# Per-layer chunk schedules for the Strassen-style FFN, with a narrow first chunk in the opening FFN, a later first normalisation, and one common order for the last down projection

A Trainium2 kernel in Tile, reviewed for correctness before it was run.

## The reference

~~~python
import math
import jax, jax.numpy as jnp
from jax import lax
import numpy as np
D_MODEL = 1024
BATCH = 1
SEQ = 512
DEPTH = 2
FOX_HEADS = 8
FOX_HEAD_DIM = 64
DIFF_HEADS = 4
DIFF_HEAD_DIM = 64
DIFF_V_DIM = 2 * DIFF_HEAD_DIM
FOX_WIDTH = FOX_HEADS * FOX_HEAD_DIM
DIFF_WIDTH = DIFF_HEADS * DIFF_V_DIM
MIX_WIDTH = FOX_WIDTH + DIFF_WIDTH
D_FF = 2816
Q_BLOCK = 128
ROPE_THETA = 10000.0
NORM_EPS = 1e-5
FFN_RES_WEIGHT = 0.5
IN_SPLITS = [FOX_WIDTH, FOX_WIDTH, FOX_WIDTH, FOX_HEADS,
             2 * DIFF_HEADS * DIFF_HEAD_DIM, 2 * DIFF_HEADS * DIFF_HEAD_DIM, DIFF_WIDTH]
IN_COLS = int(sum(IN_SPLITS))
IN_OFFSETS = [int(v) for v in np.cumsum(IN_SPLITS)[:-1]]
kernel_name = "hymba_fox_diffattn_macaron"
def _rmsnorm(x, gain):
    x32 = x.astype(jnp.float32)
    y = x32 * lax.rsqrt(jnp.mean(x32 * x32, axis=-1, keepdims=True) + NORM_EPS)
    return (y * gain.astype(jnp.float32)).astype(x.dtype)
def _swiglu(h, w_gate_up, w_down):
    g, u = jnp.split(h @ w_gate_up, 2, axis=-1)
    return (jax.nn.silu(g) * u) @ w_down
def _rope_tables(seq, dim):
    inv_freq = 1.0 / (ROPE_THETA ** (jnp.arange(0, dim, 2, dtype=jnp.float32) / dim))
    pos = jnp.arange(seq, dtype=jnp.float32)
    freqs = pos[:, None] * inv_freq[None, :]
    emb = jnp.concatenate([freqs, freqs], axis=-1)
    return jnp.cos(emb), jnp.sin(emb)
def _apply_rope(t, cos, sin):
    t32 = t.astype(jnp.float32)
    t1, t2 = jnp.split(t32, 2, axis=-1)
    rot = jnp.concatenate([-t2, t1], axis=-1)
    return (t32 * cos + rot * sin).astype(t.dtype)
def _causal_block_attention(q_f, k_f, v_f, cum_f, q_d, k_d, v_d, lam):
    B, Hf, S, Df = q_f.shape
    Hd, Dh = q_d.shape[1], q_d.shape[-1]
    Dv = v_d.shape[-1]
    nb = S // Q_BLOCK
    qf_blk = jnp.moveaxis(q_f.reshape(B, Hf, nb, Q_BLOCK, Df), 2, 0)
    cf_blk = jnp.moveaxis(cum_f.reshape(B, Hf, nb, Q_BLOCK), 2, 0)
    qd_blk = jnp.moveaxis(q_d.reshape(B, Hd, 2, nb, Q_BLOCK, Dh), 3, 0)
    k_pos = jnp.arange(S)
    scale_f = Df ** -0.5
    scale_d = Dh ** -0.5
    def one_block(args):
        qf, cf, qd, blk = args
        q_pos = blk * Q_BLOCK + jnp.arange(Q_BLOCK)
        causal = k_pos[None, :] <= q_pos[:, None]
        s_f = jnp.einsum('bhqd,bhkd->bhqk', qf, k_f).astype(jnp.float32) * scale_f
        s_f = s_f + cf[..., :, None] - cum_f[..., None, :]
        s_f = jnp.where(causal, s_f, -jnp.inf)
        p_f = jax.nn.softmax(s_f, axis=-1)
        o_f = jnp.einsum('bhqk,bhkd->bhqd', p_f.astype(v_f.dtype), v_f)
        s_d = jnp.einsum('bhcqd,bhckd->bhcqk', qd, k_d).astype(jnp.float32) * scale_d
        s_d = jnp.where(causal, s_d, -jnp.inf)
        p_d = jax.nn.softmax(s_d, axis=-1)
        a_d = p_d[:, :, 0] - lam * p_d[:, :, 1]
        o_d = jnp.einsum('bhqk,bhkd->bhqd', a_d.astype(v_d.dtype), v_d)
        return o_f, o_d
    o_f, o_d = lax.map(one_block, (qf_blk, cf_blk, qd_blk, jnp.arange(nb)))
    o_f = jnp.moveaxis(o_f, 0, 2).reshape(B, Hf, S, Df)
    o_d = jnp.moveaxis(o_d, 0, 2).reshape(B, Hd, S, Dv)
    return o_f, o_d
def _hybrid_mixer(h, w_in, forget_bias, lq1, lk1, lq2, lk2, subln, w_out, lambda_init):
    B, S, _ = h.shape
    proj = h @ w_in
    fq, fk, fv, ff, dq, dk, dv = jnp.split(proj, IN_OFFSETS, axis=-1)
    to_heads_f = lambda t: t.reshape(B, S, FOX_HEADS, FOX_HEAD_DIM).transpose(0, 2, 1, 3)
    q_f, k_f, v_f = to_heads_f(fq), to_heads_f(fk), to_heads_f(fv)
    log_f = jax.nn.log_sigmoid((ff + forget_bias).astype(jnp.float32))
    cum_f = jnp.cumsum(log_f.transpose(0, 2, 1), axis=-1)
    to_heads_d = lambda t: t.reshape(B, S, DIFF_HEADS, 2, DIFF_HEAD_DIM).transpose(0, 2, 3, 1, 4)
    cos, sin = _rope_tables(S, DIFF_HEAD_DIM)
    q_d = _apply_rope(to_heads_d(dq), cos, sin)
    k_d = _apply_rope(to_heads_d(dk), cos, sin)
    v_d = dv.reshape(B, S, DIFF_HEADS, DIFF_V_DIM).transpose(0, 2, 1, 3)
    lam = (jnp.exp(jnp.sum(lq1.astype(jnp.float32) * lk1.astype(jnp.float32)))
           - jnp.exp(jnp.sum(lq2.astype(jnp.float32) * lk2.astype(jnp.float32)))
           + lambda_init)
    o_f, o_d = _causal_block_attention(q_f, k_f, v_f, cum_f, q_d, k_d, v_d, lam)
    o_d = _rmsnorm(o_d, subln) * (1.0 - lambda_init)
    o_f = o_f.transpose(0, 2, 1, 3).reshape(B, S, FOX_WIDTH)
    o_d = o_d.transpose(0, 2, 1, 3).reshape(B, S, DIFF_WIDTH)
    return jnp.concatenate([o_f, o_d], axis=-1) @ w_out
def setup_inputs(seed: int = 0) -> dict:
    key = jax.random.key(seed)
    ks = jax.random.split(key, 20)
    nrm = lambda k, shape, fan_in: jax.random.normal(k, shape, jnp.float32) * fan_in ** -0.5
    gain = lambda k, shape: 1.0 + 0.02 * jax.random.normal(k, shape, jnp.float32)
    return {
        "x": jax.random.normal(ks[0], (BATCH, SEQ, D_MODEL), jnp.float32),
        "ffn1_norm": gain(ks[1], (DEPTH, D_MODEL)),
        "ffn1_w_gate_up": nrm(ks[2], (DEPTH, D_MODEL, 2 * D_FF), D_MODEL),
        "ffn1_w_down": nrm(ks[3], (DEPTH, D_FF, D_MODEL), D_FF),
        "mix_norm": gain(ks[4], (DEPTH, D_MODEL)),
        "w_in": nrm(ks[5], (DEPTH, D_MODEL, IN_COLS), D_MODEL),
        "forget_bias": jax.random.uniform(ks[6], (DEPTH, FOX_HEADS), jnp.float32, 1.0, 4.0),
        "lambda_q1": 0.1 * jax.random.normal(ks[7], (DEPTH, DIFF_HEAD_DIM), jnp.float32),
        "lambda_k1": 0.1 * jax.random.normal(ks[8], (DEPTH, DIFF_HEAD_DIM), jnp.float32),
        "lambda_q2": 0.1 * jax.random.normal(ks[9], (DEPTH, DIFF_HEAD_DIM), jnp.float32),
        "lambda_k2": 0.1 * jax.random.normal(ks[10], (DEPTH, DIFF_HEAD_DIM), jnp.float32),
        "diff_subln": gain(ks[11], (DEPTH, DIFF_V_DIM)),
        "w_out": nrm(ks[12], (DEPTH, MIX_WIDTH, D_MODEL), MIX_WIDTH),
        "ffn2_norm": gain(ks[13], (DEPTH, D_MODEL)),
        "ffn2_w_gate_up": nrm(ks[14], (DEPTH, D_MODEL, 2 * D_FF), D_MODEL),
        "ffn2_w_down": nrm(ks[15], (DEPTH, D_FF, D_MODEL), D_FF),
        "final_norm": gain(ks[16], (D_MODEL,)),
    }
def reference(x, ffn1_norm, ffn1_w_gate_up, ffn1_w_down, mix_norm, w_in, forget_bias,
              lambda_q1, lambda_k1, lambda_q2, lambda_k2, diff_subln, w_out,
              ffn2_norm, ffn2_w_gate_up, ffn2_w_down, final_norm):
    for layer in range(DEPTH):
        lambda_init = 0.8 - 0.6 * math.exp(-0.3 * layer)
        x = x + FFN_RES_WEIGHT * _swiglu(_rmsnorm(x, ffn1_norm[layer]),
                                         ffn1_w_gate_up[layer], ffn1_w_down[layer])
        x = x + _hybrid_mixer(_rmsnorm(x, mix_norm[layer]), w_in[layer], forget_bias[layer],
                              lambda_q1[layer], lambda_k1[layer], lambda_q2[layer],
                              lambda_k2[layer], diff_subln[layer], w_out[layer], lambda_init)
        x = x + FFN_RES_WEIGHT * _swiglu(_rmsnorm(x, ffn2_norm[layer]),
                                         ffn2_w_gate_up[layer], ffn2_w_down[layer])
    return _rmsnorm(x, final_norm)
_drawn_inputs = setup_inputs
def setup_inputs(seed=0):
    import zlib
    import numpy as np
    out = dict(_drawn_inputs(seed))
    spreads = {}
    factors = {'ffn1_norm': 4.097,
     'lambda_q2': 4.713,
     'diff_subln': 16.326,
     'ffn2_norm': 5.817,
     'final_norm': 8.139,
     'mix_norm': 2.762}
    for name, (base, spread) in spreads.items():
        noise = np.random.default_rng([zlib.crc32(name.encode()), seed]).standard_normal(out[name].shape)
        drawn = base * np.exp(spread * noise) if base else spread * noise
        out[name] = __import__('jax').numpy.asarray(drawn.astype(out[name].dtype))
    for name, factor in factors.items():
        out[name] = (out[name] * factor).astype(out[name].dtype)
    return out
~~~

## The kernel before

This version passed the check below.

Parts that the change does not touch are left out, as marked.

~~~python
import math
from contextlib import ExitStack
import concourse.bass as bass
import concourse.tile as tile
from concourse import mybir
from concourse._compat import with_exitstack
F32 = mybir.dt.float32
F32R = mybir.dt.float32r
BF16 = mybir.dt.bfloat16
AF = mybir.ActivationFunctionType
ALU = mybir.AluOpType
AX = mybir.AxisListType
P = 128
S = 512
D = 1024
KT = D // P
KP = KT // 2
FF = 2816
DEPTH = 2
FOX_H = 8
DIFF_H = 4
NB = S // P
EPS = 1e-5
WARM = 18
V_BANKS = "aaab"
LAG = 1
LEAD = 70
TARGET = [128, 238, 290, 344, 393, 490, 497, 522, 525, 552, 560, 590, 604, 616]
CHUNKS = (512, 512, 256, 512, 512, 512)
COL0 = [sum(CHUNKS[:i]) for i in range(len(CHUNKS))]
BLOCKS = ("11", "12", "21", "22")
B11, B21, B22, T1, T2, T3, T4 = range(7)
XFORM = {"1": B11, "2": B21, "3": B22, "4": T4, "5": T1, "6": T2, "7": T3}
STEADY = "1562734"
FIRST = "1256374"
FINAL = "1265734"
def rf(t):
    return t.bitcast(F32)
@with_exitstack
def trunk(ctx, tc, xT, x, gains, gain_row, w_gu, w_dn, w_in, w_ff, w_out, fbias, lams, subln, consts, rope, out):
    nc = tc.nc
    act, dve, pool, pe, sp = nc.scalar, nc.vector, nc.gpsimd, nc.tensor, nc.sync
    const = ctx.enter_context(tc.tile_pool(name="const", bufs=1))
    sb = ctx.enter_context(tc.tile_pool(name="sb", bufs=1))
    sm = ctx.enter_context(tc.tile_pool(name="sm", bufs=4))
    ps = ctx.enter_context(tc.tile_pool(name="ps", bufs=1, space=bass.MemoryType.PSUM))
    dram = ctx.enter_context(tc.tile_pool(name="dram", bufs=2, space=bass.MemoryType.DRAM))
    turn = {}
    def nxt(key, n):
        i = turn.get(key, 0)
        turn[key] = i + 1
        return i % n
    def psum(tag, name=None):
        return ps.tile([P, S], F32, tag=tag, name=name or f"ps_{tag}", bufs=3 if tag == "a" else 5)
    def home(tag, shape, dt, name):
        return sb.tile(shape, dt, tag=tag, name=name, bufs=1)
    def t_tile(shape, dt, name, i=None):
        return home(f"t{nxt('t', 6) if i is None else i}", shape, dt, name)
    step = [1024]
    def split(src, hi, lo):
        act.copy(out=hi, in_=src)
        dve.tensor_tensor(out=lo, in0=src, in1=rf(hi), op=ALU.subtract)
        return hi, lo
    def split_w(src, hi, lo):
        w = min(step[0], src.shape[-1])
        for o in range(0, src.shape[-1], w):
            split(src[:, o:o + w], hi[:, o:o + w], lo[:, o:o + w])
# ... lines 68 to 71 left out
    def raw_tile(tag, cols, src):
        t = home(tag, [P, 1024], F32, "raw")
        w = min(step[0], cols)
        for o in range(0, cols, w):
            sp.dma_start(out=t[:, o:o + w], in_=src[:, o:o + w])
        return t[:, :cols]
    RING = ("G4", "G3", "G2", "G0", "G1")
    MIX = ("G1", "G2", "G0")
    stream = []
    busy = set()
    def forms(order, groups, cols, where, ring0):
        raw = {}
        keys = [(f, h) for f in order for h in range(groups)]
        if order == FIRST:
            keys[:2 * groups] = [(f, h) for h in range(groups) for f in order[:2]]
        seen = set()
        last = {"11": ("2", "6"), "12": ("3",), "22": ("4",), "5": ("5", "6"), "7": ("7",)}
        def get(b, h, must=True):
            if (b, h) in raw:
                return raw[b, h]
            tag = where(b, h)[0]
            if tag in busy:
                assert not must, (tag, b, h)
                return None
            busy.add(tag)
            if b in "57":
                one, two = {"5": ("21", "22"), "7": ("11", "21")}[b]
                t = raw_tile(tag, cols, where(one, h)[1])
                pool.dma_start(out=t, in_=where(two, h)[1], accum_op=ALU.add)
            else:
                t = raw_tile(tag, cols, where(b, h)[1])
            raw[b, h] = t
            return t
        uses = {"1": "11", "2": "12", "5": "5", "6": "5", "3": "12", "7": "7", "4": "22"}
        def make(f, h, tag):
            src = get(uses[f], h)
            if f == "6":
                src = get("11", h)
                dve.tensor_tensor(out=src, in0=get("5", h), in1=src, op=ALU.add)
            w = split_w(src, *ring_tile(tag, cols))
            seen.add((f, h))
            if f in "26" and ("2", h) in seen and ("6", h) in seen:
                dve.tensor_tensor(out=raw["12", h], in0=raw["12", h], in1=raw["11", h], op=ALU.add)
            for b, fs in last.items():
                if f in fs and all((g, h) in seen for g in fs):
                    busy.discard(where(b, h)[0])
            return w
        i = ring0
        for f, h in keys:
            tag = RING[i % 5]
            i += 1
            stream.append((tag, 9 if f in "57" else 6, lambda f=f, h=h: get(uses[f], h, False),
                           lambda f=f, h=h, tag=tag: make(f, h, tag)))
        return i
    def gu_units(n, c, order, i):
        groups = 2 if CHUNKS[c] == 512 else 1
        base = sum(8 if w == 512 else 4 for w in CHUNKS[:c])
        tags = {("11", 0): "R0", ("11", 1): "R1", ("7", 0): "R2", ("22", 0): "V0", ("7", 1): "V1",
                ("22", 1): "V2", ("12", 0): "V3", ("12", 1): "V4", ("5", 0): "s0", ("5", 1): "s1"}
        return forms(order, groups, 1024, lambda b, h: (
            tags.get((b, h)), w_gu[n, base + BLOCKS.index(b) * groups + h] if b in BLOCKS else None), i)
    def dn_units(n, c, order, i):
        cols = CHUNKS[c] // 256 * 512
        base = sum(CHUNKS[:c]) // 256 * 4 * 512
        tags = {"11": "s2", "7": "R2", "22": "V0", "12": "V3", "5": "s0"}
        def where(b, h):
            src = None
            if b in BLOCKS:
                o = base + BLOCKS.index(b) * cols
                src = w_dn[n, o * P:(o + cols) * P].rearrange("(p s) -> p s", p=P)
            return tags.get(b), src
        return forms(order, 1, cols, where, i)
    def plain(src, raw_tag, tag):
        got = []
        def need():
            if not got and raw_tag not in busy:
                busy.add(raw_tag)
                got.append(raw_tile(raw_tag, 1024, src))
        def make():
            need()
            busy.discard(raw_tag)
            if tag is None:
                w = xt_[len_x.pop(0)]
                return split(got[0], w[:, 0:1024], w[:, 1024:2048])
            return split(got[0], *ring_tile(tag, 1024))
        return tag, 3, need, make
    NCH = len(CHUNKS)
    PARTS = [("u", 0)]
    for c in range(1, NCH):
        PARTS += [("u", c), ("d", c - 1)]
    PARTS.append(("d", NCH - 1))
    def part_order(kind, c):
        if kind == "u":
            return FIRST if c == 0 else STEADY
        return FINAL if c == NCH - 1 else STEADY
    xt_ = [None] * KP
    len_x = list(range(KP)) * DEPTH
    OUT_K = (4, 5, 6, 7, 0, 1, 2)
    for n in range(2 * DEPTH):
        l = n // 2
        if n % 2 == 1:
            for i in range(24 + len(OUT_K)):
                k = OUT_K[i - 24] if i >= 24 else None
                tag = MIX[i % 3] if i < 24 else None if k >= 4 else MIX[(i - 28) % 3]
                stream.append(plain(w_in[l, i] if i < 24 else w_out[l, k], f"R{(i + 1) % 3}", tag))
        r = 0
        for kind, c in PARTS:
            r = (gu_units if kind == "u" else dn_units)(n, c, part_order(kind, c), r)
    ready, running = [], []
    pos = [0]
    live = set()
    now = [None]
    def ensure(n):
        while len(ready) < n and pos[0] < len(stream):
            tag, _, _, make = stream[pos[0]]
            if tag in live:
                return
            pos[0] += 1
            if tag is not None:
                live.add(tag)
            ready.append((tag, make()))
            for i, (_, early, need, _) in enumerate(stream[pos[0]:pos[0] + 9]):
                if i < early and running:
                    need()
    def next_w(ahead=4, keep=False):
        live.discard(now[0])
        ensure(1 + ahead)
        tag, w = ready.pop(0)
        now[0] = None if keep else tag
        return w
    gains_sb = const.tile([P, 7, KT], F32, name="gains_sb")
    ngains = const.tile([P, 7, KT], F32, name="ngains")
    warm_in = const.tile([P, 5], BF16, name="warm_in")
    pool.memset(warm_in, 0.0)
    zero = const.tile([P, 1], F32, name="zero")
# ... lines 207 to 210 left out
    for i in range(WARM):
        pe.matmul(warm_ps[0:1, :], warm_in[:, 0:1], warm_in[:, 0:1].broadcast_to([P, S]), start=True, stop=True)
    ident = const.tile([P, P], F32, name="ident")
    identb = const.tile([P, P], BF16, name="identb")
    maskw = const.tile([P, S], BF16, name="maskw")
    maskb = maskw[:, S - P:S]
    ones = const.tile([P, P], F32R, name="ones")
    eps_t = const.tile([P, 1], F32, name="eps_t")
    subln_sb = const.tile([P, DEPTH], F32, name="subln_sb")
    fb_sb = const.tile([P, DEPTH, NB, FOX_H], F32, name="fb_sb")
    pt3 = [const.tile([P, 256], F32R, name=f"pt3_{j}") for j in range(2)]
    xs = [const.tile([P, D], F32, name=f"x{t}") for t in range(NB)]
# ... lines 223 to 235 left out
    def refine(y, v, t):
# ... lines 237 to 239 left out
        dve.tensor_tensor(out=y, in0=y, in1=t, op=ALU.mult)
    norm = {}
    def squares(half):
        if "ss" not in norm:
            norm["ss"] = sm.tile([P, NB], F32, tag="ss", name="ss", bufs=2)
        for t in (2 * half, 2 * half + 1):
            sq = home("s2", [P, 1024], F32, "sq")
            act.activation(out=sq, in_=xs[t], func=AF.Square, accum_out=norm["ss"][:, t:t + 1])
    def rms(ss=None):
        st = sm.tile([P, 4, NB], F32, tag="nst", name="nst", bufs=2)
        v, t, rc, nr = [st[:, i] for i in range(4)]
        dve.tensor_scalar(out=v, in0=norm.pop("ss") if ss is None else ss, scalar1=1.0 / D, scalar2=EPS,
                          op0=ALU.mult, op1=ALU.add)
        act.activation(out=rc, in_=v, func=AF.Sqrt)
        dve.reciprocal(out=rc, in_=rc)
        refine(rc, v, t)
        dve.tensor_scalar(out=nr, in0=rc, scalar1=-1.0, scalar2=None, op0=ALU.mult)
        norm["rc"], norm["nr"] = rc, nr
    def turn_x(half, kp, tag=None):
        p = psum(tag or "ab"[nxt("turn", 2)], "ps_t")
# ... lines 260 to 278 left out
    def form_tiles(i, name):
        return home(f"XA{i}", [P, 2, 4, 256], F32R, name), home(f"XB{i}", [P, 2, 3, 256], F32R, name)
    def form(xf, f, ts):
        t, i = (xf[0], f) if f < 4 else (xf[1], f - 4)
        return t[:, 0, i, ts], t[:, 1, i, ts]
    def form_split(t, ws, i0, i1):
        split(ws, t[:, 0, i0:i1], t[:, 1, i0:i1])
    def prep_forms(n, half, kp, src=None):
        src = turn_x(half, kp) if src is None else src
        g = [gains_sb[:, n, 2 * kp + e:2 * kp + e + 1] for e in range(2)]
        ng = ngains[:, n, 2 * kp:2 * kp + 1]
        if half == 0:
            b = bt[kp] = t_tile([P, 2, 256], F32, "bt", kp)
            for e in range(2):
                act.activation(out=b[:, e], in_=src[:, e], func=AF.Copy, scale=g[e])
            xt_[kp] = form_tiles(kp, f"xf{kp}")
            form_split(xt_[kp][0], b, 0, 2)
            return
        b = bt.pop(kp)
        w = home(f"w{kp % 2}", [P, 5, 256], F32, "ws")
        act.activation(out=w[:, 0], in_=src[:, 1], func=AF.Copy, scale=g[1])
# ... lines 300 to 307 left out
    def mm3(p, lhs, rhs, start, stop, again=False):
# ... lines 309 to 311 left out
        pe.matmul(p, ll, rh, start=False, stop=stop, skip_group_check=again)
    def product(q, h, per, cols, xf, pp, p_done):
        f = XFORM[q]
        start, again = q in "125", q in "6743"
        kps = len(xf)
        wh, wl = next_w()
        for p in range(2):
            ts = slice(p * P, (p + 1) * P)
            for i in range(per):
                kp = h * per + i
                sl = slice(i * cols, (i + 1) * cols)
                mm3(pp[p][:, 0:cols], form(xf[kp], f, ts), (wh[:, sl], wl[:, sl]),
                    start and kp == 0, kp == kps - 1, again)
            if (h + 1) * per == kps:
                p_done(q, p)
    def banks(tag, name):
        return [psum(tag, name) for p in range(2)]
    def gate_up(c, order, after):
        cols = CHUNKS[c]
        units = 2 if cols == 512 else 1
        own = {}
        r = (4 + 4 * c) % 6
        spots = {nm: [(r + 2 * i + p) % 6 for p in range(2)] for i, nm in enumerate(("p1", "p5", "u2"))}
        tl = {nm: [None, None] for nm in spots}
        hs = [[None, None], [None, None]]
        pa = banks("b", "ps_c")
        def keep(nm, p, src):
            t = tl[nm][p] = t_tile([P, S], F32, nm, spots[nm][p])
            act.copy(out=t[:, 0:cols], in_=src[:, 0:cols])
        def done(q, p):
            rc, nr = norm["rc"], norm["nr"]
            t1, t2 = p, 2 + p
            cs = slice(0, cols)
            def w(nm):
                return tl[nm][p][:, cs]
            if q == "1":
                keep("p1", p, pa[p])
            elif q == "5":
                keep("p5", p, own["c"][p])
            elif q == "6":
                keep("u2", p, pa[p])
            elif q == "2":
                dve.tensor_tensor(out=w("p1"), in0=own["b"][p][:, cs], in1=w("p1"), op=ALU.add)
                act.activation(out=w("p1"), in_=w("p1"), func=AF.Silu, scale=rc[:, t1:t1 + 1])
            elif q == "7":
                dve.tensor_tensor(out=w("p5"), in0=pa[p][:, cs], in1=w("p5"), op=ALU.add)
            elif q == "3":
                dve.tensor_tensor(out=w("u2"), in0=own["c"][p][:, cs], in1=w("u2"), op=ALU.add)
                norm["mark"] = act.activation(out=w("u2"), in_=w("u2"), func=AF.Silu, scale=rc[:, t2:t2 + 1])
            if q == "4":
                dve.scalar_tensor_tensor(out=w("p1"), in0=pa[p][:, cs], scalar=nr[:, t1:t1 + 1], in1=w("p1"),
                                         op0=ALU.mult, op1=ALU.mult)
                hs[0][p] = w("p1")
            if q == ("3" if order.index("3") > order.index("7") else "7"):
                dve.scalar_tensor_tensor(out=w("p5"), in0=w("p5"), scalar=nr[:, t2:t2 + 1], in1=w("u2"),
                                         op0=ALU.mult, op1=ALU.mult)
                hs[1][p] = w("p5")
        keys = [(q, h) for q in order for h in range(units)]
        if order == FIRST:
            keys[:2 * units] = [(q, h) for h in range(units) for q in order[:2]]
        for i, (q, h) in enumerate(keys):
            if q == "2":
                pp = own["b"] = own.get("b") or banks("b", "ps_2")
            elif q in "53":
                pp = own["c"] = own.get("c") or banks("a", "ps_5")
            else:
                pp = pa
            product(q, h, KP // units, cols, list(xt_), pp, done)
            for f in after.pop(i, ()):
                f()
        assert not after
        return hs
    def turn_h(c, hs, where, yf):
        out_ = []
        for kp in range(CHUNKS[c] // 256):
            def one(kp=kp):
                pj = [psum("ab"[j], "ps_t") for j in range(2)]
                for j in range(2):
                    for e in range(2):
                        for p in range(2):
                            o = (2 * kp + e) * P
                            pe.transpose(pj[j][:, e * 256 + p * P:e * 256 + (p + 1) * P], hs[j][p][:, o:o + P], ident)
                s1, s2 = [p.rearrange("p (e s) -> p e s", e=2) for p in pj]
                b = home(f"b{kp}", [P, 2, 256], F32, "hb")
# ... lines 396 to 400 left out
                rest(w, b[:, 1])
                if where[kp][0] == "X":
                    f = form_tiles(where[kp][1], "hf")
                    parts = [(f[1], w[:, 2:5], 0, 3), (f[0], w[:, 0:2], 2, 4)]
                else:
                    t = home(where[kp], [P, 2, 7, 256], F32R, "hf")
                    f = t, t[:, :, 4:7]
                    parts = [(t, w, 2, 7)]
                yf.append(f)
                form_split(f[0], b, 0, 2)
                for p in parts:
                    form_split(*p)
            out_.append(one)
        return out_
    def down(c, order, after, yf, x_done):
        pa, own = banks("b", "ps_c"), {}
        kps = CHUNKS[c] // 256
        def upd(t, half, src, scale):
            xc = xs[t][:, half * S:(half + 1) * S]
            dve.scalar_tensor_tensor(out=xc, in0=src, scalar=scale, in1=xc, op0=ALU.mult, op1=ALU.add)
        def done(q, p):
            t1, t2 = p, 2 + p
            if q == "1":
                upd(t1, 0, pa[p], 0.5)
            elif q == "5":
                upd(t2, 1, own["c"][p], -0.5)
            elif q == "6":
                upd(t2, 0, pa[p], 0.5)
            elif q == "2":
                upd(t1, 0, own["b"][p], 0.5)
            elif q == "7":
                upd(t2, 1, pa[p], -0.5)
            elif q == "3":
                upd(t2, 0, own["c"][p], 0.5)
            else:
                upd(t1, 1, pa[p], -0.5)
        for i, q in enumerate(order):
            if q == "2":
                pp = own["b"] = banks("b", "ps_2")
            elif q in "53":
                pp = own["c"] = own.get("c") or banks("a", "ps_5")
            else:
                pp = pa
            product(q, 0, kps, S, yf, pp, done)
            for f in after.pop(i, ()):
                f()
            x_done(q)
    def ffn(pieces, x_done):
        hs, yf = {}, {}
        def turned(c):
            yf[c] = []
            fs = turn_h(c, hs.pop(c), (("X", 2), ("X", 3)) if c == NCH - 1 else ("y0", "y1"), yf[c])
            return {1 + i: [f] for i, f in enumerate(fs)}
        for kind, c in PARTS:
            order = part_order(kind, c)
            if kind == "u":
                hs[c] = gate_up(c, order, pieces if c == 0 else turned(c - 1))
            else:
                after = turned(NCH - 1) if c == NCH - 2 else {}
                down(c, order, after, yf.pop(c), x_done if c == NCH - 1 else lambda q: None)
    side = {}
    LENT = ("s0", "s1", "s2", "V0", "V1", "V2", "V3", "V4")
    def mixer_loads(l):
        rt = home("V4", [P, 2, S], F32, "rope")
        lt = t_tile([P, 7, 64], F32, "lt")
        tri_f = home("V1", [P, S], F32, "tri_f")
        side.update(rope=rt, lt=lt, tri_f=tri_f)
        with tc.issue_after(norm["mark"].ins):
            act.dma_start(out=rt, in_=rope)
            act.dma_start(out=lt[:, 0:4], in_=lams[l:l + 1].partition_broadcast(P))
            act.dma_start(out=lt[:, 6], in_=w_ff[l])
            act.dma_start(out=tri_f, in_=consts[:, 2 * P:2 * P + S])
    def mixer(l, n_next, mid):
# ... lines 474 to 476 left out
        for k in range(KT):
            xk, o = xt_[k // 2], (k % 2) * S
            xg.append((xk[:, o:o + S], xk[:, 2 * S + o:3 * S + o]))
        rope_t = [side["rope"][:, i] for i in range(2)]
        lt, tri_f = side["lt"], side["tri_f"]
# ... lines 482 to 484 left out
        PR = {3: 0, 2: 512, 1: 896, 0: 1152}
# ... lines 486 to 500 left out
        ls = sm.tile([P, 2], F32, tag="ls", name="ls", bufs=1)
        dve.tensor_reduce(out=ls, in_=lp, axis=AX.X, op=ALU.add)
        nlam = sm.tile([P, 1], F32, tag="nlam", name="nlam", bufs=1)
        sub_s = sm.tile([P, 1], F32, tag="sub_s", name="sub_s", bufs=1)
        dve.tensor_scalar(out=sub_s, in0=subln_sb[:, l:l + 1], scalar1=1.0 - lam_init, scalar2=None, op0=ALU.mult)
        HH = 2 * FOX_H
        wfs = sm.tile([P, KT, HH], F32R, tag="wfs", name="wfs", bufs=1)
# ... lines 508 to 511 left out
        def finish_norm():
            p = psum("b")
            pe.matmul(p, rf(ones), nrm.pop("dg"), start=True, stop=True)
            rb = nrm["rb"] = bb[0]
            act.copy(out=rb, in_=p)
            for i in range(2):
                dve.tensor_tensor(out=rope_t[i], in0=rope_t[i], in1=rb, op=ALU.mult)
            exl = sm.tile([P, 2], F32, tag="exl", name="exl", bufs=1)
# ... lines 520 to 522 left out
        def diag():
            dg = t_tile([P, S], F32, "dg")
            for b in range(NB):
                db, r = dg[:, b * P:(b + 1) * P], norm["rc"][:, b:b + 1]
                if b < 2:
                    dve.tensor_scalar(out=db, in0=ident, scalar1=r, scalar2=None, op0=ALU.mult)
# ... lines 529 to 547 left out
        def diff_v():
            rc = norm["rc"]
            yield from v_mm()
            pv = nrm.pop("pv")
            for t in range(NB):
                vh, vl = y_pair(t)
                act.activation(out=vh, in_=pv[t], func=AF.Copy, scale=rc[:, t:t + 1])
                dve.scalar_tensor_tensor(out=vl, in0=pv[t], scalar=rc[:, t:t + 1], in1=rf(vh),
                                         op0=ALU.mult, op1=ALU.subtract)
                vd.append((vh, vl))
        def fox_v():
            rc = norm["rc"]
            yield from v_mm()
            pv = nrm.pop("pv")
            for t in range(NB):
                v = home(f"V{t}", [P, 2 * S], F32R, f"vf{t}")
                v4 = v.rearrange("p (j c d) -> p j c d", c=4, d=64)
                ps4 = pv[t].rearrange("p (j c d) -> p j c d", c=2, d=64)
                act.activation(out=v4[:, :, 0::3, :], in_=ps4, func=AF.Copy, scale=rc[:, t:t + 1])
                for c in range(2):
                    dve.scalar_tensor_tensor(out=v4[:, :, 1 + c, :], in0=ps4[:, :, c, :], scalar=rc[:, t:t + 1],
                                             in1=rf(v4[:, :, 3 * c, :]), op0=ALU.mult, op1=ALU.subtract)
                vf.append(v)
        cum_d = dram.tile([FOX_H, S], F32, name="cum_d")
        def gates():
# ... lines 573 to 581 left out
            NZ = NB * FOX_H
# ... lines 583 to 616 left out
        SCALE = -0.125
# ... lines 618 to 638 left out
        def evict(name, c, p, res):
# ... lines 640 to 653 left out
            else:
                res[1] = split_k(t, res[1])
        def proj(name, first=False):
            res, wait = [], []
            for c in range(2):
                wh, wl = next_w(2 if name != ("f", 3) else 1 - c)
                p = psum("a")
                for k in range(KT):
                    sl = slice(k * P, (k + 1) * P)
                    mm3(p, (wh[:, sl], wl[:, sl]), xg[k], k == 0, k == KT - 1)
                    if wait and k == 3:
                        finish_norm()
                        evict(*wait.pop())
                    yield 3
                if first and c == 0:
                    nrm["dg"] = diag()
                    wait.append((name, c, p, res))
                else:
                    evict(name, c, p, res)
# ... lines 673 to 686 left out
        def softmax_step(u, qb):
            kind, h = units[u]
            n = (qb + 1) * P
            st = sm.tile([P, 6], F32, tag="st", name="st", bufs=6)
# ... lines 691 to 795 left out
        def diff_norm():
            v_d = dram.tile([DIFF_H, S], F32, name="v_d")
            ms_d = dram.tile([DIFF_H, S], F32, name="ms_d")
# ... lines 799 to 816 left out
        GROUPS = [(t, c) for t in range(2) for c in range(2)]
        def take_wo(k):
            if k not in wo:
                wo[k] = next_w(0, keep=True)
            return wo[k]
        def out_mm(p, g, half, k, first, last):
            (t, c), (wh, wl) = g, wo[k]
            ts = slice((2 * half + t) * P, (2 * half + t + 1) * P)
# ... lines 825 to 849 left out
        def out_rest():
# ... lines 851 to 856 left out
            for g in GROUPS:
                out_mm(po1[g], g, 0, 3, False, True)
                out_add(po1[g], g, 0)
            GR2 = [(t, c) for c in range(2) for t in range(2)]
            po2 = {g: psum("a" if i < 3 else "b") for i, g in enumerate(GR2)}
            for k in (4, 5, 6, 7):
                for g in GR2:
                    out_mm(po2[g], g, 1, k, k == 4, False)
            for kp in range(KP):
                prep_forms(n_next, 0, kp)
            squares(0)
            for k in (3, 1):
# ... lines 869 to 879 left out
        def filler():
# ... lines 881 to 896 left out
            yield from out_early()
        head = proj(("d", 0), first=True)
        for _ in range(KT // 2):
            next(head)
# ... lines 901 to 911 left out
        target = [LEAD] + TARGET
        for s in range(4 * len(units) + 5 + LAG):
            u, i = divmod(s, 4)
            def pace(j):
                a = target[min(u, len(target) - 1)]
                b = target[min(u + 1, len(target) - 1)]
                fill_to(a + (b - a) * (3 * i + j) / 12)
            now, later[:] = list(later[:1]), later[1:]
            v, kb = divmod(s - 4 - LAG, 4)
            if 0 <= v < len(units):
                trans_step(v, kb)
            pace(1)
            if u < len(units):
                softmax_step(u, i)
            pace(2)
            for f in now:
                f()
            v, kb = divmod(s - 5 - LAG, 4)
            if 0 <= v < len(units):
                pv_step(v, kb)
            pace(3)
        while later:
            later.pop(0)()
        run(fill)
        out_rest()
    last_ = {}
    def tail(q):
        gr, st = last_.get("gr"), last_.get("st")
        def cols(c):
            return slice(c * S, (c + 1) * S)
# ... lines 942 to 966 left out
            pool.tensor_tensor(out=xs[t][:, cols(c)], in0=xs[t][:, cols(c)], in1=gr[:, cols(c)], op=ALU.mult)
        if q == "1":
            gr = last_["gr"] = home("XA0", [P, D], F32, "gr")
            sp.dma_start(out=gr, in_=gain_row.partition_broadcast(P))
            last_["st"] = sm.tile([P, 5, NB], F32, tag="fst", name="fst", bufs=1)
            with tc.issue_after(norm["mark"].ins):
                act.activation(out=zero, in_=zero, func=AF.Sqrt)
            eps_z = last_["eps"] = sm.tile([P, 1], F32, tag="nlam", name="eps_z", bufs=1)
            dve.tensor_scalar(out=eps_z, in0=zero, scalar1=EPS, scalar2=None, op0=ALU.add)
        elif q == "6":
            for t in (0, 1):
                early_half(t, 0)
        elif q == "7":
            for t in (2, 3):
                early_half(t, 1)
        elif q == "3":
            for t in (2, 3):
                sq(t, 0)
            finish(2, 1)
        elif q == "4":
            for t in (0, 1):
                sq(t, 1)
            finish(0, 0)
    held = []
    def to_next(prep, first, q):
        if q == "1":
            opened.clear()
            first()
        elif q == "6":
            for kp in (0, 1):
                prep(0, kp, None)
        elif q == "3":
            held[:] = [turn_x(1, 2, "a"), turn_x(1, 3, "b")]
        elif q == "4":
            for kp in (0, 1):
                prep(1, kp, turn_x(1, kp, "b"))
    def rest_of(prep):
        s1 = [turn_x(0, kp, "a") for kp in (2, 3)]
        for kp in (2, 3):
            prep(0, kp, s1[kp - 2])
    def second_rest(prep):
        for kp in (2, 3):
            prep(1, kp, held.pop(0))
    def sums():
        squares(0)
        squares(1)
        rms()
    xf = home("y0", [P, KP, 2, S], F32, "xin")
    def load_xt(half, kp):
        hs = slice(half * 256, half * 256 + 256)
        sp.dma_start(out=xf[:, kp, :, hs], in_=xT[:, kp, :, hs])
    pool.tensor_scalar(out=ngains, in0=gains_sb, scalar1=-1.0, scalar2=None, op0=ALU.mult)
    load_xt(0, 0)
    step[0] = 512
    ensure(1)
    load_xt(0, 1)
    ensure(2)
    step[0] = 1024
    for kp in (0, 1):
        prep_forms(0, 0, kp, xf[:, kp, :, 0:256])
    load_xt(0, 2)
    load_xt(0, 3)
    ensure(4)
    for kp in (2, 3):
        prep_forms(0, 0, kp, xf[:, kp, :, 0:256])
    for kp in range(KP):
        load_xt(1, kp)
    first_consts()
    running.append(True)
    def first_forms(kps):
        for kp in kps:
            prep_forms(0, 1, kp, xf[:, kp, :, 256:512])
    def first_rms():
        acc = t_tile([P, S], F32, "acc", 5)
        for k in range(KT):
            src = xf[:, k // 2, k % 2, :]
            sq = acc if k == 0 else home(f"b{k % 2}", [P, S], F32, "sq")
            act.activation(out=sq, in_=src, func=AF.Square)
            if k:
                dve.tensor_tensor(out=acc, in0=acc, in1=sq, op=ALU.add)
        p = psum("a")
        for b in range(NB):
            pe.matmul(p[:, b:b + 1], acc[:, b * P:(b + 1) * P], rf(ones[:, 0:1]), start=True, stop=True)
        rms(p[:, 0:NB])
    def load_x():
        for t in range(NB):
            sp.dma_start(out=xs[t], in_=x[t * P:(t + 1) * P, :])
    pieces = {0: [lambda: first_forms((0, 1))], 1: [lambda: first_forms((2, 3)), first_rms], 6: [load_x]}
    for l in range(DEPTH):
        n = 3 * l + 1
        plain_ = lambda half, kp, src, n=n: prep_plain(n, half, kp, src)
        forms_ = lambda half, kp, src, n=n: prep_forms(n + 1, half, kp, src)
        nforms_ = lambda half, kp, src, n=n: prep_forms(n + 2, half, kp, src)
        ffn(pieces, lambda q, l=l: to_next(plain_, lambda: mixer_loads(l), q))
        second_rest(plain_)
        def mid():
            rest_of(plain_)
            sums()
        mixer(l, n + 1, mid)
        pieces = {0: [lambda: [forms_(1, kp, None) for kp in (0, 1)]],
                  1: [lambda: [forms_(1, kp, None) for kp in (2, 3)], lambda: squares(1), rms]}
        if l < DEPTH - 1:
            ffn(pieces, lambda q: to_next(nforms_, lambda: None, q))
            pieces = {0: [lambda f=nforms_: rest_of(f)], 1: [lambda f=nforms_: second_rest(f), sums]}
        else:
            ffn(pieces, tail)
def _consts(np):
    c = np.zeros((P, P + 640), np.float32)
    i = np.arange(P)
    c[i, i] = 1.0
    c[:, P:2 * P] = np.where(i[None, :] <= i[:, None], 0.0, 1e30)
    c[:, 2 * P:2 * P + S] = (np.arange(S)[None, :] >= i[:, None]).astype(np.float32)
    inv = (1.0 / (np.float32(10000.0) ** (np.arange(0, 64, 2, dtype=np.float32) / np.float32(64)))).astype(np.float32)
    fr = (np.arange(S, dtype=np.float32)[:, None] * inv[None, :]).astype(np.float32)
    cos, sin = np.cos(fr).T.astype(np.float32), np.sin(fr).T.astype(np.float32)
    r = np.stack([np.concatenate([cos] * 4), np.concatenate([sin, -sin] * 2)], 1)
    return c, np.ascontiguousarray(r, np.float32)
def kernel(**inp):
# ... lines 1085 to 1089 left out
    def by_k(w):
        *b, K, N = w.shape
        w = w.reshape(*b, K // P, P, N // P, P)
        nb = len(b)
        return w.transpose(*range(nb), nb + 2, nb + 1, nb, nb + 3)
    arrays = {}
    arrays["xT"] = con(a["x"][0].T.reshape(KP, 2, P, S).transpose(2, 0, 1, 3))
    arrays["x"] = con(a["x"][0])
    g = [a[n][l] for l in range(DEPTH) for n in ("ffn1_norm", "mix_norm", "ffn2_norm")] + [a["final_norm"]]
    arrays["gains"] = con(np.stack(g).reshape(7, KT, P).transpose(2, 0, 1))
    def blocks(w, cols):
        w = w.reshape(-1, 2, P, 2, cols)
        return [w[:, e, :, c] for c in range(2) for e in range(2)]
    gu, dn = [], []
    for l in range(DEPTH):
        for j in (1, 2):
            wg, wd = a[f"ffn{j}_w_gate_up"][l], a[f"ffn{j}_w_down"][l]
            parts = []
            for c0, w in zip(COL0, CHUNKS):
                b = blocks(np.stack([wg[:, c0:c0 + w], wg[:, FF + c0:FF + c0 + w]], 1), w)
                for m in b:
                    parts.append(m.reshape(-1, 1024 // w, P, w).transpose(0, 2, 1, 3).reshape(-1, P, 1024))
            gu.append(np.concatenate(parts))
            parts = []
            for c0, w in zip(COL0, CHUNKS):
                for m in blocks(wd[c0:c0 + w].reshape(w, 2, S), S):
                    parts.append(m.transpose(1, 0, 2).reshape(-1))
            dn.append(np.concatenate(parts))
    arrays["gain_row"] = con(a["final_norm"][None])
    arrays["w_gu"] = con(np.stack(gu))
    arrays["w_dn"] = con(np.stack(dn))
    wi = a["w_in"]
    fq, fk, fv = wi[..., 0:512], wi[..., 512:1024], wi[..., 1024:1536]
    ff = wi[..., 1536:1544]
    dq, dk, dv = wi[..., 1544:2056], wi[..., 2056:2568], wi[..., 2568:3080]
    def v_blocks(w):
        return w.reshape(DEPTH, 4, 2, P, 512).transpose(0, 1, 3, 2, 4).reshape(DEPTH, 4, P, 1024)
    def qk_blocks(q, k):
        b = np.stack([by_k(q), by_k(k)], 2)
        return b.reshape(DEPTH, 8, P, 1024)
    qf, qd = qk_blocks(fq, fk), qk_blocks(dq, dk)
    arrays["w_in"] = con(np.concatenate(
        [qd[:, :4], v_blocks(dv), qd[:, 4:], qf[:, :2], v_blocks(fv), qf[:, 2:]], 1))
    arrays["w_ff"] = con(ff.reshape(DEPTH, KT, P, 8).transpose(0, 2, 1, 3).reshape(DEPTH, P, KT * 8))
    arrays["w_out"] = con(a["w_out"].reshape(DEPTH, KT, P, D))
    arrays["fbias"] = con(np.tile(a["forget_bias"][:, None, :], (1, NB, 1)))
    arrays["lams"] = con(np.stack([a[n] for n in ("lambda_q1", "lambda_k1", "lambda_q2", "lambda_k2")], 1))
# ... lines 1137 to 1139 left out
    aps = [nc.dram_tensor(n, v.shape, mybir.dt.from_np(v.dtype), kind="ExternalInput").ap()
           for n, v in arrays.items()]
    aps.append(nc.dram_tensor("out", (S, D), F32, kind="ExternalOutput").ap())
# ... lines 1143 to 1148 left out
~~~

## The change

The opening FFN should reach its first matmuls sooner, so its chunk list now starts with a 256-column chunk, while the other three FFNs keep the old list through `PARTS_OF[n]`. The narrow chunk runs its seven products one unit each. The first RMS statistics are therefore computed after the third product, and the eviction that needs them is postponed from product 2 to product 6. The start-up loads and weight splits are re-sequenced to match. The last down projection drops its special `FINAL` order for `STEADY`, with the follow-up hooks moved to products by which the quarter they use is complete.

~~~diff
--- before.py
+++ after.py
@@ -25,16 +25,14 @@
 V_BANKS = "aaab"
 LAG = 1
 LEAD = 70
 TARGET = [128, 238, 290, 344, 393, 490, 497, 522, 525, 552, 560, 590, 604, 616]
-CHUNKS = (512, 512, 256, 512, 512, 512)
-COL0 = [sum(CHUNKS[:i]) for i in range(len(CHUNKS))]
+PARTS_OF = [(256, 512, 512, 512, 512, 512)] + [(512, 512, 256, 512, 512, 512)] * (2 * DEPTH - 1)
 BLOCKS = ("11", "12", "21", "22")
 B11, B21, B22, T1, T2, T3, T4 = range(7)
 XFORM = {"1": B11, "2": B21, "3": B22, "4": T4, "5": T1, "6": T2, "7": T3}
 STEADY = "1562734"
 FIRST = "1256374"
-FINAL = "1265734"
 def rf(t):
     return t.bitcast(F32)
 @with_exitstack
 def trunk(ctx, tc, xT, x, gains, gain_row, w_gu, w_dn, w_in, w_ff, w_out, fbias, lams, subln, consts, rope, out):
@@ -123,17 +121,17 @@
             stream.append((tag, 9 if f in "57" else 6, lambda f=f, h=h: get(uses[f], h, False),
                            lambda f=f, h=h, tag=tag: make(f, h, tag)))
         return i
     def gu_units(n, c, order, i):
-        groups = 2 if CHUNKS[c] == 512 else 1
-        base = sum(8 if w == 512 else 4 for w in CHUNKS[:c])
+        groups = PARTS_OF[n][c] // 256
+        base = sum(8 if w == 512 else 4 for w in PARTS_OF[n][:c])
         tags = {("11", 0): "R0", ("11", 1): "R1", ("7", 0): "R2", ("22", 0): "V0", ("7", 1): "V1",
                 ("22", 1): "V2", ("12", 0): "V3", ("12", 1): "V4", ("5", 0): "s0", ("5", 1): "s1"}
         return forms(order, groups, 1024, lambda b, h: (
             tags.get((b, h)), w_gu[n, base + BLOCKS.index(b) * groups + h] if b in BLOCKS else None), i)
     def dn_units(n, c, order, i):
-        cols = CHUNKS[c] // 256 * 512
-        base = sum(CHUNKS[:c]) // 256 * 4 * 512
+        cols = PARTS_OF[n][c] // 256 * 512
+        base = sum(PARTS_OF[n][:c]) // 256 * 4 * 512
         tags = {"11": "s2", "7": "R2", "22": "V0", "12": "V3", "5": "s0"}
         def where(b, h):
             src = None
             if b in BLOCKS:
@@ -154,17 +152,15 @@
                 w = xt_[len_x.pop(0)]
                 return split(got[0], w[:, 0:1024], w[:, 1024:2048])
             return split(got[0], *ring_tile(tag, 1024))
         return tag, 3, need, make
-    NCH = len(CHUNKS)
+    NCH = len(PARTS_OF[0])
     PARTS = [("u", 0)]
     for c in range(1, NCH):
         PARTS += [("u", c), ("d", c - 1)]
     PARTS.append(("d", NCH - 1))
     def part_order(kind, c):
-        if kind == "u":
-            return FIRST if c == 0 else STEADY
-        return FINAL if c == NCH - 1 else STEADY
+        return FIRST if (kind, c) == ("u", 0) else STEADY
     xt_ = [None] * KP
     len_x = list(range(KP)) * DEPTH
     OUT_K = (4, 5, 6, 7, 0, 1, 2)
     for n in range(2 * DEPTH):
@@ -325,11 +321,10 @@
             if (h + 1) * per == kps:
                 p_done(q, p)
     def banks(tag, name):
         return [psum(tag, name) for p in range(2)]
-    def gate_up(c, order, after):
-        cols = CHUNKS[c]
-        units = 2 if cols == 512 else 1
+    def gate_up(cols, first, c, order, after):
+        units = cols // 256
         own = {}
         r = (4 + 4 * c) % 6
         spots = {nm: [(r + 2 * i + p) % 6 for p in range(2)] for i, nm in enumerate(("p1", "p5", "u2"))}
         tl = {nm: [None, None] for nm in spots}
@@ -338,9 +333,13 @@
         def keep(nm, p, src):
             t = tl[nm][p] = t_tile([P, S], F32, nm, spots[nm][p])
             act.copy(out=t[:, 0:cols], in_=src[:, 0:cols])
         def done(q, p):
-            rc, nr = norm["rc"], norm["nr"]
+            late = {"2": "", "6": "62"} if first and c == 0 else {}
+            for r in late.get(q, q):
+                done_one(r, p)
+        def done_one(q, p):
+            rc, nr = norm.get("rc"), norm.get("nr")
             t1, t2 = p, 2 + p
             cs = slice(0, cols)
             def w(nm):
                 return tl[nm][p][:, cs]
@@ -380,11 +379,11 @@
             for f in after.pop(i, ()):
                 f()
         assert not after
         return hs
-    def turn_h(c, hs, where, yf):
+    def turn_h(cols, hs, where, yf):
         out_ = []
-        for kp in range(CHUNKS[c] // 256):
+        for kp in range(cols // 256):
             def one(kp=kp):
                 pj = [psum("ab"[j], "ps_t") for j in range(2)]
                 for j in range(2):
                     for e in range(2):
@@ -411,11 +410,11 @@
                 for p in parts:
                     form_split(*p)
             out_.append(one)
         return out_
-    def down(c, order, after, yf, x_done):
+    def down(order, after, yf, x_done):
         pa, own = banks("b", "ps_c"), {}
-        kps = CHUNKS[c] // 256
+        kps = len(yf)
         def upd(t, half, src, scale):
             xc = xs[t][:, half * S:(half + 1) * S]
             dve.scalar_tensor_tensor(out=xc, in0=src, scalar=scale, in1=xc, op0=ALU.mult, op1=ALU.add)
         def done(q, p):
@@ -444,21 +443,21 @@
             product(q, 0, kps, S, yf, pp, done)
             for f in after.pop(i, ()):
                 f()
             x_done(q)
-    def ffn(pieces, x_done):
+    def ffn(n, pieces, x_done):
         hs, yf = {}, {}
         def turned(c):
             yf[c] = []
-            fs = turn_h(c, hs.pop(c), (("X", 2), ("X", 3)) if c == NCH - 1 else ("y0", "y1"), yf[c])
+            fs = turn_h(PARTS_OF[n][c], hs.pop(c), (("X", 2), ("X", 3)) if c == NCH - 1 else ("y0", "y1"), yf[c])
             return {1 + i: [f] for i, f in enumerate(fs)}
         for kind, c in PARTS:
             order = part_order(kind, c)
             if kind == "u":
-                hs[c] = gate_up(c, order, pieces if c == 0 else turned(c - 1))
+                hs[c] = gate_up(PARTS_OF[n][c], n == 0, c, order, pieces if c == 0 else turned(c - 1))
             else:
                 after = turned(NCH - 1) if c == NCH - 2 else {}
-                down(c, order, after, yf.pop(c), x_done if c == NCH - 1 else lambda q: None)
+                down(order, after, yf.pop(c), x_done if c == NCH - 1 else lambda q: None)
     side = {}
     LENT = ("s0", "s1", "s2", "V0", "V1", "V2", "V3", "V4")
     def mixer_loads(l):
         rt = home("V4", [P, 2, S], F32, "rope")
@@ -972,15 +971,14 @@
             with tc.issue_after(norm["mark"].ins):
                 act.activation(out=zero, in_=zero, func=AF.Sqrt)
             eps_z = last_["eps"] = sm.tile([P, 1], F32, tag="nlam", name="eps_z", bufs=1)
             dve.tensor_scalar(out=eps_z, in0=zero, scalar1=EPS, scalar2=None, op0=ALU.add)
-        elif q == "6":
+        elif q == "7":
             for t in (0, 1):
                 early_half(t, 0)
-        elif q == "7":
+        elif q == "3":
             for t in (2, 3):
                 early_half(t, 1)
-        elif q == "3":
             for t in (2, 3):
                 sq(t, 0)
             finish(2, 1)
         elif q == "4":
@@ -991,9 +989,9 @@
     def to_next(prep, first, q):
         if q == "1":
             opened.clear()
             first()
-        elif q == "6":
+        elif q == "7":
             for kp in (0, 1):
                 prep(0, kp, None)
         elif q == "3":
             held[:] = [turn_x(1, 2, "a"), turn_x(1, 3, "b")]
@@ -1018,22 +1016,19 @@
     pool.tensor_scalar(out=ngains, in0=gains_sb, scalar1=-1.0, scalar2=None, op0=ALU.mult)
     load_xt(0, 0)
     step[0] = 512
     ensure(1)
-    load_xt(0, 1)
+    for kp in range(1, KP):
+        load_xt(0, kp)
+    step[0] = 1024
     ensure(2)
-    step[0] = 1024
-    for kp in (0, 1):
-        prep_forms(0, 0, kp, xf[:, kp, :, 0:256])
-    load_xt(0, 2)
-    load_xt(0, 3)
-    ensure(4)
-    for kp in (2, 3):
+    for kp in range(KP):
         prep_forms(0, 0, kp, xf[:, kp, :, 0:256])
     for kp in range(KP):
         load_xt(1, kp)
+    running.append(True)
+    ensure(3)
     first_consts()
-    running.append(True)
     def first_forms(kps):
         for kp in kps:
             prep_forms(0, 1, kp, xf[:, kp, :, 256:512])
     def first_rms():
@@ -1050,27 +1045,27 @@
         rms(p[:, 0:NB])
     def load_x():
         for t in range(NB):
             sp.dma_start(out=xs[t], in_=x[t * P:(t + 1) * P, :])
-    pieces = {0: [lambda: first_forms((0, 1))], 1: [lambda: first_forms((2, 3)), first_rms], 6: [load_x]}
+    pieces = {0: [lambda: first_forms((0, 1))], 1: [lambda: first_forms((2, 3))], 2: [first_rms], 6: [load_x]}
     for l in range(DEPTH):
         n = 3 * l + 1
         plain_ = lambda half, kp, src, n=n: prep_plain(n, half, kp, src)
         forms_ = lambda half, kp, src, n=n: prep_forms(n + 1, half, kp, src)
         nforms_ = lambda half, kp, src, n=n: prep_forms(n + 2, half, kp, src)
-        ffn(pieces, lambda q, l=l: to_next(plain_, lambda: mixer_loads(l), q))
+        ffn(2 * l, pieces, lambda q, l=l: to_next(plain_, lambda: mixer_loads(l), q))
         second_rest(plain_)
         def mid():
             rest_of(plain_)
             sums()
         mixer(l, n + 1, mid)
         pieces = {0: [lambda: [forms_(1, kp, None) for kp in (0, 1)]],
                   1: [lambda: [forms_(1, kp, None) for kp in (2, 3)], lambda: squares(1), rms]}
         if l < DEPTH - 1:
-            ffn(pieces, lambda q: to_next(nforms_, lambda: None, q))
+            ffn(2 * l + 1, pieces, lambda q: to_next(nforms_, lambda: None, q))
             pieces = {0: [lambda f=nforms_: rest_of(f)], 1: [lambda f=nforms_: second_rest(f), sums]}
         else:
-            ffn(pieces, tail)
+            ffn(2 * l + 1, pieces, tail)
 def _consts(np):
     c = np.zeros((P, P + 640), np.float32)
     i = np.arange(P)
     c[i, i] = 1.0
@@ -1102,17 +1097,19 @@
         return [w[:, e, :, c] for c in range(2) for e in range(2)]
     gu, dn = [], []
     for l in range(DEPTH):
         for j in (1, 2):
+            chunks = PARTS_OF[2 * l + j - 1]
+            col0 = [sum(chunks[:i]) for i in range(len(chunks))]
             wg, wd = a[f"ffn{j}_w_gate_up"][l], a[f"ffn{j}_w_down"][l]
             parts = []
-            for c0, w in zip(COL0, CHUNKS):
+            for c0, w in zip(col0, chunks):
                 b = blocks(np.stack([wg[:, c0:c0 + w], wg[:, FF + c0:FF + c0 + w]], 1), w)
                 for m in b:
                     parts.append(m.reshape(-1, 1024 // w, P, w).transpose(0, 2, 1, 3).reshape(-1, P, 1024))
             gu.append(np.concatenate(parts))
             parts = []
-            for c0, w in zip(COL0, CHUNKS):
+            for c0, w in zip(col0, chunks):
                 for m in blocks(wd[c0:c0 + w].reshape(w, 2, S), S):
                     parts.append(m.transpose(1, 0, 2).reshape(-1))
             dn.append(np.concatenate(parts))
     arrays["gain_row"] = con(a["final_norm"][None])
~~~

## The check

The check is the build for the chip, then a run in the instruction-level simulator with its race detector on. The run must end, and the outputs must be finite and agree with the reference within bounds. The ways it can end:

A. it passes
B. a data race: two accesses to the same memory (SBUF, PSUM or DRAM) that nothing orders, a PSUM bank conflict among them
C. a semaphore race: a wait that different increments can meet, or an increment or clear that is not ordered with a wait and can change what the wait sees
D. deadlock or hang: instructions wait on each other for ever, whether the build finds the cycle, the simulator stops, or the run times out
E. NaN or inf turns up in an output or on the way
F. wrong values: finite, but they differ from the reference by more than the check allows
G. a read of memory that was never written or still holds another tile's data, or an access out of bounds
H. the build refuses the kernel: no space, an operand or instruction that the hardware rules do not allow, or a check of the builder such as low-precision accumulation
I. the chip stops the program with an error

## The review, before the run

**First chunk of FFN 0, tags `t0` to `t5` (least trusted).** `gate_up(256, True, 0, FIRST, pieces)` has `units = 1`, so the seven keys are 1, 2, 5, 6, 3, 7, 4. With `r = (4 + 4*0) % 6 = 4`, `spots` gives p1 to `t4`,`t5`, p5 to `t0`,`t1` and u2 to `t2`,`t3`.

Product "1" now finishes at i=0, because `(h + 1) * per == kps` holds for h=0, per=4. There `keep("p1", 1, ...)` makes the first write to the p1[1] tile in `t5`.

`pieces` runs `first_rms` at i=2. Its first line is `acc = t_tile([P, S], F32, "acc", 5)`, which is also tag `t5`, and `home` gives every tag `bufs=1`. So `acc` needs the only `t5` slot after p1[1] has taken it.

p1[1] is far from released at that point. Its remaining accessors are the DVE add and `act.activation(out=w("p1"), ..., func=AF.Silu, scale=rc[:, t1:t1 + 1])`. Both moved to product "6" (i=3) by `late = {"2": "", "6": "62"}`. After them come the multiply under "4" and the transposes in `turn_h`.

The Silu needs `rc`, which comes from `rms(p[:, 0:NB])`, which comes from matmuls over `acc`. The ring is: `acc` waits for the release of p1[1], that release waits for the Silu, the Silu waits for `rc`, and `rc` waits for `acc`. Reordering cannot break it, because tiles of one tag are first written in code order.

The old version escaped this. With 512 columns the keys began (1,0),(2,0),(1,1),(2,1), so `first_rms` ran at i=1 while p1 was first kept at i=2. There p1[1] simply waited for `acc`.

**Other `t` tags in the same chunk: safe.** `bt[kp]` occupies `t0` to `t3`. `first_forms` at i=0 and i=1 pops and finishes them before p5 (i=2) and u2 (i=3) need those slots.

**`rc` as a Python value: safe.** `done_one` uses `norm.get`, and only "2", "3", "4" and "7" use the values. All of these run after i=2.

**PSUM: safe.** Tag a has 3 banks: two for `own["c"]`, leaving one for the sum of squares. Tag b has 5: two for `pa`, two for `own["b"]`, which is held longer until "6", and one spare. The product accumulations each have their own bank, and the sum-of-squares matmuls are each complete in themselves, so no `start` clears bits that another group still needs.

**Weight stream: safe.** In chunk 0, `R0` and `s0` leave `busy` after "6", `R2` after "7" and `V0` after "4". After `ensure(3)` the look-ahead finds `R0` and `s0` busy and returns None. Chunk 1 needs both only after "6" has been made, so `assert not must` holds. The unit total per FFN is unchanged, so the ring hands over to `MIX` as before.

**Weight layout: safe.** Host packing uses `PARTS_OF[2 * l + j - 1]`, and device bases use `PARTS_OF[n]`. Both FFN shapes give 5*8+4 = 44 blocks and 2816 rows, so `np.stack` is legal.

**Last down projection in `STEADY`: safe.** In order 1, 5, 6, 2, 7, 3, 4, rows t1 half 0 are complete after "2", so the hook at "7" is valid. Rows t2 half 1 are complete after "7" and t2 half 0 after "3", which fits `turn_x(1, ...)` at "3" and `prep(1, ...)` at "4". At "7" the third a bank is free. `tail` follows the same logic.

**`y0`: safe.** `xf` is last read in `first_rms`, before chunk 1 turns chunk 0 into `y0`.

**Numerics.** The seven-product algebra and F32R splits are untouched.

Chances: A 5, B 1, C 1, D 86, E 1, F 2, G 2, H 2, I 0.

Forecast: D

## The result

The version deadlocked.

~~~text
DeadlockException: Deadlock detected!
Tile acc_336 (needed by I-337, InstActivation from kernel.py::1039) is waiting for a slot of tag 't5' of pool 'sb' (bufs=1); all of that tag's slots are held by p1_229.
Tile sq_344 (needed by I-345, InstActivation from kernel.py::1039) is waiting for a slot of tag 'b1' of pool 'sb' (bufs=1); all of that tag's slots are held by sq_338.
Tile sq_347 (needed by I-348, InstActivation from kernel.py::1039) is waiting for a slot of tag 'b0' of pool 'sb' (bufs=1); all of that tag's slots are held by sq_341.
Tile wg_594 (needed by I-595, InstTensorCopy from kernel.py::59) is waiting for a slot of tag 'G1' of pool 'sb' (bufs=1); all of that tag's slots are held by wg_446.
Tile wg_616 (needed by I-617, InstTensorCopy from kernel.py::59) is waiting for a slot of tag 'G4' of pool 'sb' (bufs=1); all of that tag's slots are held by wg_477.
Tile sub_s_10975 (needed by I-10976, InstTensorScalarPtr from kernel.py::504) is waiting for a slot of tag 'sub_s' (without tag= or offset=, a tile's tag is its name) of pool 'sm' (bufs=1); all of that tag's slots are held by sub_s_2973.
Tile wg_633 (needed by I-634, InstTensorCopy from kernel.py::59) is waiting for a slot of tag 'G3' of pool 'sb' (bufs=1); all of that tag's slots are held by wg_513.
Tile raw_636 (needed by I-637, InstDMACopy from kernel.py::74) is waiting for a slot of tag 'R2' of pool 'sb' (bufs=1); all of that tag's slots are held by raw_305.
Tile raw_675 (needed by I-676, InstDMACopy from kernel.py::74) is waiting for a slot of tag 'V3' of pool 'sb' (bufs=1); all of that tag's slots are held by raw_376.
Tile raw_728 (needed by I-729, InstDMACopy from kernel.py::74) is waiting for a slot of tag 'V0' of pool 'sb' (bufs=1); all of that tag's slots are held by raw_577.
Tile raw_772 (needed by I-773, InstDMACopy from kernel.py::74) is waiting for a slot of tag 'R1' of pool 'sb' (bufs=1); all of that tag's slots are held by raw_171.
Tile raw_774 (needed by I-775, InstDMACopy from kernel.py::74) is waiting for a slot of tag 's0' of pool 'sb' (bufs=1); all of that tag's slots are held by raw_579.
Tile raw_854 (needed by I-855, InstDMACopy from kernel.py::74) is waiting for a slot of tag 'V1' of pool 'sb' (bufs=1); all of that tag's slots are held by raw_378.
Tile raw_868 (needed by I-869, InstDMACopy from kernel.py::74) is waiting for a slot of tag 'V4' of pool 'sb' (bufs=1);
  line 1140, in kernel: with tile.TileContext(nc) as tc:
~~~

## The repair

A later version passed the same check. Against the failing version:

~~~diff
--- before.py
+++ after.py
@@ -1026,19 +1026,19 @@
     for kp in range(KP):
         load_xt(1, kp)
     running.append(True)
     ensure(3)
     first_consts()
     def first_forms(kps):
         for kp in kps:
             prep_forms(0, 1, kp, xf[:, kp, :, 256:512])
     def first_rms():
-        acc = t_tile([P, S], F32, "acc", 5)
+        acc = home("y1", [P, S], F32, "acc")
         for k in range(KT):
             src = xf[:, k // 2, k % 2, :]
             sq = acc if k == 0 else home(f"b{k % 2}", [P, S], F32, "sq")
             act.activation(out=sq, in_=src, func=AF.Square)
             if k:
                 dve.tensor_tensor(out=acc, in0=acc, in1=sq, op=ALU.add)
         p = psum("a")
         for b in range(NB):
             pe.matmul(p[:, b:b + 1], acc[:, b * P:(b + 1) * P], rf(ones[:, 0:1]), start=True, stop=True)
~~~

## Why

**The fault.** In the first FFN's first chunk, two tiles share the one slot of tag `t5`, and the one written first cannot be released without a value made from the other. `home` gives every tag `bufs=1`.

**Code order.** `gate_up(PARTS_OF[n][c], n == 0, c, ...)` with 256 columns has `units = 1`, so `FIRST` gives the keys 1, 2, 5, 6, 3, 7, 4 at i = 0 to 6. With c = 0, `r = (4 + 4 * c) % 6` is 4, so p1 takes `t4` for p = 0 and `t5` for p = 1.

- The holder comes first. Product "1" completes at i=0, and `keep("p1", p, pa[p])` makes the first write to p1[1] in `t5`.
- The waiter comes later. After product "5" (i=2) the hook `2: [first_rms]` runs, and its first line is `acc = t_tile([P, S], F32, "acc", 5)`, also `t5`.

**The cycle.** `acc` waits for p1[1] to be released. p1[1] is still to be read by the Silu with `scale=rc[:, t1:t1 + 1]`, traced at "6" (i=3) through `{"2": "", "6": "62"}`. It is read again at "4" and by the transposes of `turn_h`. That `rc` comes from `rms(p[:, 0:NB])`, whose matmuls read `acc`. Nothing in the ring can move. The first `Tile` line of the message is exactly this pair: `acc_336` waits for `t5`, held by `p1_229`.

**Lines that follow from it.** In `first_rms` the squares use `b1` at k=1 and `b0` at k=2, then `b1` at k=3 and `b0` at k=4. The k=1 and k=2 squares are released only after their adds into `acc`, which cannot run. This matches `sq_344` waiting for `sq_338` and `sq_347` waiting for `sq_341`. The `G`, `R`, `V`, `s0` and `sub_s` entries concern weight tiles and mixer tiles. They are read here as work stalled behind the ring; the message is cut off and does not rank them.

**Why the old version passed.** With 512 columns the keys began (1,0), (2,0), (1,1), (2,1). `first_rms` ran at i=1 and product "1" completed at i=2. `acc` was then written before p1[1] on `t5`, needed nothing from p1, and p1[1] simply waited for it.

**What reversed the order.** The narrow chunk is enough. `product` calls `p_done` before the hooks of that i, so in a one-unit chunk every hook comes after the first write of p1. Keeping `first_rms` at i=1 would still have put it behind p1 (not run).

**The repair.** The single changed line, `acc = home("y1", [P, S], F32, "acc")`, takes `acc` off `t5`. The printed code next uses `y1` in `turn_h` for a second `kp`. Chunk 0 has only one `kp`, so that first happens for chunk 1, inside `gate_up` of chunk 2, where waiting for `acc` is harmless. `acc` can be written and summed, `rc` appears, and p1[1] can be finished and released. The dependence is removed, not hidden.

**Not changed by the repair.** The `STEADY` order for the last down projection, the moved `to_next` and `tail` hooks, the start-up loads, the per-FFN weight packing and `late` all stand unchanged in the version that passed.

**Not settled.** Whether other free tags would have served, and what the repair costs in time, is not shown.

## On a chip

Nothing ran, because the build found the cycle over the slots and stopped at the exit of the `TileContext`. The wait is real under this allocation: the page "Debugging Trainium Hangs" of the Trainium skill lists an unsatisfiable set of dependencies or waits as a cause of hangs. If the write of `acc` went ahead without the wait, it would overwrite a p1 tile still to be read, which follows from the code and was not run.

## The review in hindsight

The review named the fault and its letter. The deciding step was computing the slots with numbers: "With `r = (4 + 4*0) % 6 = 4`, `spots` gives p1 to `t4`,`t5`", and then noticing that `acc` asks for index 5 of the same family.

It then placed both first writes in trace order, i=0 for p1[1] and i=2 for `acc`, and followed the release of p1[1] through the Silu and `rc` back to `acc`. Comparing with the old version's trace, where `first_rms` came before the first `keep`, showed why the same two tiles on one tag had been harmless until the chunk was narrowed.

The first of the four waits in its ring, `acc` on the release of p1[1], is the first `Tile` line of the tool's message; the message does not print the other three. It did not mention the blocked squares on `b0` and `b1`, which are only a consequence.

## What to carry to other kernels

When a change makes a loop shorter or moves a hook, recompute which tile of each single-slot tag is written first, because an order that was safe may turn round without any edit to the allocations. For every pair on one slot, ask whether any reader or later writer of the earlier tile needs, through any chain, a value made from the later tile. If work on a tile is postponed until a statistic is ready, check that the scratch for that statistic does not sit on that tile's slot.
